# A change to a kernel

A Trainium2 kernel in raw Bass. Each change is traced through the code before it is run; then its result is given, and at the end why.

## The inputs

From the reference program:

~~~python
D_MODEL = 1024
BATCH = 1
SEQ = 1024
DEPTH = 2
DEC_BATCH = 8
DEC_SEQ = 8
PAST_LEN = 4096
PAGE_SIZE = 128
HEAD_DIM = 64
A_HEADS = 8
A_KV_HEADS = 2
A_GROUP = A_HEADS // A_KV_HEADS
A_WINDOW = 128
A_Q = A_HEADS * HEAD_DIM
A_KV = A_KV_HEADS * HEAD_DIM
B_WIDTH = D_MODEL // 2
CONV_WIDTH = 3
C_WIDTH = D_MODEL // 2
POOL_WINDOWS = (2, 4, 8, 16)
C_GROUPS = len(POOL_WINDOWS)
C_GROUP_WIDTH = C_WIDTH // C_GROUPS
POOL_MAX = max(POOL_WINDOWS)
D_HEADS = 8
D_QKV = D_HEADS * HEAD_DIM
D_BRANCHES = ((128, 1), (512, 4), (2048, 16))
D_WINDOW_MAX = max(w for w, _ in D_BRANCHES)
EVEN_IN = A_Q + 2 * A_KV + 3 * B_WIDTH
EVEN_MIX = A_Q + B_WIDTH
ODD_IN = C_WIDTH + 3 * D_QKV
ODD_MIX = C_WIDTH + D_QKV
D_MLP = 4 * D_MODEL
N_EVEN = (DEPTH + 1) // 2
N_ODD = DEPTH // 2
DEEPNORM_ALPHA = (2 * DEPTH) ** 0.25
DEEPNORM_BETA = (8 * DEPTH) ** -0.25
LN_EPS = 1e-5
kernel_name = "hybrid_swa_conv_pool_dilated_step"
~~~

The reference program's inputs, by name, type and shape:

~~~text
x_prompt: float32 [1, 1024, 1024]
x_sample: float32 [8, 8, 1024]
cache_a_k: float32 [1, 8, 128, 2, 64]
cache_a_v: float32 [1, 8, 128, 2, 64]
state_b_conv: float32 [1, 8, 2, 512]
state_c_pool: float32 [1, 8, 15, 512]
cache_d_k: float32 [1, 8, 2048, 8, 64]
cache_d_v: float32 [1, 8, 2048, 8, 64]
even_w_in: float32 [1, 1024, 2304]
even_b_in: float32 [1, 2304]
a_sinks: float32 [1, 8]
b_conv_w: float32 [1, 3, 512]
even_w_out: float32 [1, 1024, 1024]
even_b_out: float32 [1, 1024]
odd_w_in: float32 [1, 1024, 2048]
odd_b_in: float32 [1, 2048]
c_w_group: float32 [1, 4, 128, 128]
c_scale: float32 [1, 512]
odd_w_out: float32 [1, 1024, 1024]
odd_b_out: float32 [1, 1024]
mlp_w1: float32 [2, 1024, 4096]
mlp_w2: float32 [2, 4096, 1024]
ln1_g: float32 [2, 1024]
ln1_b: float32 [2, 1024]
ln2_g: float32 [2, 1024]
ln2_b: float32 [2, 1024]
~~~

## The kernel

This version passes the check below. Parts that the changes do not touch are left out, as marked.

~~~python
import numpy as np
import concourse.bass as bass
from concourse import mybir
from contextlib import ExitStack
P = 128
D_MODEL, SEQ, DEC_BATCH, DEC_SEQ = 1024, 1024, 8, 8
NS = DEC_BATCH * DEC_SEQ
NT = SEQ + NS
KC = D_MODEL // P
HD = 64
A_HEADS, A_WINDOW = 8, 128
B_WIDTH, CONV_W = 512, 3
D_HEADS = 8
D_BRANCHES = ((128, 1), (512, 4), (2048, 16))
D_WINDOW = 2048
# ... lines 16 to 20 left out
NEG = -1.0e30
N_HB = 8
# ... lines 23 to 25 left out
EVEN_IN, EVEN_OUT, MLP_TILES, ODD_IN, ODD_OUT = 18, 8, 64, 16, 8
# ... lines 27 to 29 left out
T_OIN = T_MLP[0] + MLP_TILES
T_OOUT = T_OIN + ODD_IN
W_TILES = T_MLP[1] + MLP_TILES
NSLOT = 4
NRAW = 2
C_EBIN = 0
C_CONV = C_EBIN + EVEN_IN
C_EBOUT = C_CONV + CONV_W * 4
C_OBIN = C_EBOUT + KC
C_CSCALE = C_OBIN + ODD_IN
C_OBOUT = C_CSCALE + 4
C_LNG = C_OBOUT + KC
C_LNB = C_LNG + 4 * KC
# ... lines 43 to 45 left out
U_MLP = (U_EOUT + 3 * EVEN_OUT, U_EOUT + 3 * EVEN_OUT + N_HB * 24 + 3 * ODD_IN + 12 + 3 * ODD_OUT)
U_OIN = U_MLP[0] + N_HB * 24
U_OOUT = U_OIN + 3 * ODD_IN + 12
H_UNITS = 12 * N_HB
XS_IN, XS_MIX0, XS_LN0, XS_LN1, XS_MIX1, XS_LN2 = 0, 3, 6, 30, 54, 57
# ... lines 51 to 56 stand in the diff
    return U_EIN + 12 * s + (8 + j + 1 if s < 4 else 4 + j + 1)
def build(nc, io):
    F32, F32R = mybir.dt.float32, mybir.dt.float32r
    ALU, ACT, AX = mybir.AluOpType, mybir.ActivationFunctionType, mybir.AxisListType
    ctx = ExitStack()
    with ctx:
        place = [nc.sbuf_base + (-nc.sbuf_base) % 64]
        def at(name, shape, dtype, offset):
            return nc.alloc_sbuf_tensor_at(name, shape, dtype, offset=offset)
# ... lines 66 to 69 left out
        def small(name, shape):
            n = 4
            for s in shape[1:]:
                n *= s
            return at(name, shape, F32, room(n))
        R = KC * NT * 4
        o_xr, o_hr, o_xs = room(R), room(R), room(2 * R)
        o_ws, o_wr, o_scr = room(NSLOT * 8192), room(NRAW * 4096), room(18432)
# ... lines 78 to 80 left out
        Y = at("Y", [P, KC, NT], F32, o_hr)
# ... lines 82 to 95 left out
        BAS = at("BAS", [P, 4, 192], F32, q + 30016)
        QS = at("QS", [P, DEC_BATCH, 4, DEC_SEQ], F32, q + 33088)
        SMA = at("SMA", [P, 4, 256], F32, o_scr)
        PTA = at("PTA", [P, 8, P], F32, o_scr + 4096)
        OTA = at("OTA", [P, 4, P], F32, o_scr + 8192)
        BA = at("BA", [P, 2, 4, 256], F32, o_scr + 10240)
        VT0 = at("VT0", [P, 2, 384], F32, o_scr)
        KTD = at("KTD", [P, 4, NT], F32, o_xr)
        VD = at("VD", [P, 8, 512], F32, o_xr + R // 2)
        PA = at("PA", [P, 16 + SEQ], F32, o_scr)
        PB = at("PB", [P, 16 + SEQ], F32, o_scr + 4160)
        PO = at("PO", [P, NT], F32, o_scr + 8320)
        SA = at("SA", [P, DEC_BATCH, 23], F32, o_scr + 12672)
        SB = at("SB", [P, DEC_BATCH, 23], F32, o_scr + 13408)
        VT1 = at("VT1", [P, 2, 384], F32, o_scr + 14144)
        TH = at("TH", [P, 2, SEQ], F32, o_xs)
        SMD = at("SMD", [P, 2, SEQ], F32, o_xs + 8192)
        PTD = at("PTD", [P, 2, 8, P], F32, o_xs + 16384)
# ... lines 114 to 125 stand in the diff
        RC = small("RC", [P, 4, 16])
        CS = small("CS", [P, 4, DEC_BATCH, 2 + DEC_SEQ])
        BCO = small("BCO", [P, 4, 2])
        KN = small("KN", [NS, 512])
        VN = small("VN", [NS, 512])
        US = small("US", [P, 4, DEC_BATCH, POOL_HIST + DEC_SEQ])
        UO = small("UO", [P, 4, POOL_HIST])
        BNS = small("BNS", [P, 12])
        MV = small("MV", [P, 2])
        VE = small("VE", [P, 1])
        SD = small("SD", [P, 1])
# ... lines 137 to 142 stand in the diff
        SUM = small("SUM", [P, 2, 4])
        RD = small("RD", [P, 2, 4])
        GW = small("GW", [P, 4, P])
        assert place[0] <= nc.sbuf_top, (place[0], nc.sbuf_top)
        PS = ctx.enter_context(nc.psum_tensor("PS", [P, 8, 512], F32))
        FT = PS[:, 0:2, :].rearrange("p a b -> p (a b)")
        def bank(b, n=512):
            return PS[:, b, 0:n]
        def sem(name):
            return ctx.enter_context(nc.semaphore(name))
        x_in = [sem(f"x_in{g}") for g in range(3)]
        xr_in = [[sem(f"xr{l}_in{g}") for g in range(3)] for l in range(2)]
        spilled = sem("spilled")
        ident_in, cols_in, kca_in, biasa_in = sem("ident_in"), sem("cols_in"), sem("kca_in"), sem("biasa_in")
        states_in, qs_ready, bas_in, vca_in = sem("states_in"), sem("qs_ready"), sem("bas_in"), sem("vca_in")
        w_in = [sem(f"w_in{r}") for r in range(NRAW)]
        w_hi, w_split = sem("w_hi"), sem("w_split")
        p_mm, p_evac = sem("p_mm"), sem("p_evac")
        h_mm, h_evac, h_sq, hid_hi, hid_ready = sem("h_mm"), sem("h_evac"), sem("h_sq"), sem("hid_hi"), sem("hid_ready")
        x_hi, x_split, x_scaled = sem("x_hi"), sem("x_split"), sem("x_scaled")
        ft_mm, ve_ready, std_ready, zn_ready = sem("ft_mm"), sem("ve_ready"), sem("std_ready"), sem("zn_ready")
        bt_mm, b_evac, b_hi = sem("bt_mm"), sem("b_evac"), sem("b_hi")
        dve_link, vt_mm, vt_evac = sem("dve_link"), sem("vt_mm"), sem("vt_evac")
        kn_mm, kn_evac = sem("kn_mm"), sem("kn_evac")
        kct_mm, kct_evac = sem("kct_mm"), sem("kct_evac")
        sa_mm, sa_max, sa_exp, sa_prob, pta_mm, pta_evac = (sem("sa_mm"), sem("sa_max"), sem("sa_exp"),
                                                            sem("sa_prob"), sem("pta_mm"), sem("pta_evac"))
        oa_mm, oa_evac, ota_mm, ota_evac = sem("oa_mm"), sem("oa_evac"), sem("ota_mm"), sem("ota_evac")
        th_in = [sem("th_in0"), sem("th_in1")]
        sd_mm, sd_max, sd_exp, ptd_mm, ptd_evac = sem("sd_mm"), sem("sd_max"), sem("sd_exp"), sem("ptd_mm"), sem("ptd_evac")
        od_mm, od_evac = sem("od_mm"), sem("od_evac")
        ks_in, vs_in, bs_in = sem("ks_in"), sem("vs_in"), sem("bs_in")
        ktc_mm, ktc_evac, qbd_ready, ss_mm, ss_max, ss_exp, ss_prob = (
# ... lines 176 to 181 stand in the diff
        def tile_rows(t):
            return NS if t == N_TILES - 1 else P
        def job_a(n):
            qb, half = divmod(n, 2)
            if n == N_JOBS_A - 1:
                return 192, 2, 0
            return (P, 1, 0) if qb == 0 else (2 * P, 2, (qb - 1) * P)
        def pieces_d(m):
            nk = m % 8 + 1
            return [(k, min(4, nk - k)) for k in range(0, nk, 4)]
        piece_base = [0]
# ... lines 193 to 198 stand in the diff
            def weight(t, first=0):
                if t >= NRAW:
                    sp.wait_ge(w_split, t - NRAW + 1)
                sp.dma_start(WR[:, t % NRAW, :], io["w"][t, :, :]).then_inc(w_in[t % NRAW], 16)
            def weight_loop(i, t0, j):
                t = 8 * i + (t0 + j)
                sp.wait_ge(w_split, t - NRAW + 1)
                sp.dma_start(WR[:, (t0 + j) % NRAW, :],
                             io["w"][bass.ds(t, 1), :, :].rearrange("a p n -> (a p) n")).then_inc(w_in[(t0 + j) % NRAW], 16)
            for t in range(2):
                weight(t)
            for g, (c0, gw) in enumerate(GROUP):
# ... lines 211 to 214 left out
            sp.wait_ge(p_evac, U_EOUT)
            sp.wait_ge(kn_evac, 1)
            sp.wait_ge(bco_ready, 4)
            sp.dma_start(io["a_k"][:, :], KTA[:, SEQ - A_WINDOW:SEQ]).then_inc(stored_a, 16)
            sp.dma_start(io["a_v"][:, :], VA[:, 7, :]).then_inc(stored_a, 16)
            for b in range(DEC_BATCH):
                rows = slice(b * DEC_SEQ, (b + 1) * DEC_SEQ)
                sp.dma_start(io["a_ks"][b, A_WINDOW - DEC_SEQ:, :], KN[rows, 0:P]).then_inc(stored_a, 16)
                sp.dma_start(io["a_vs"][b, A_WINDOW - DEC_SEQ:, :], VA[rows, 8, :]).then_inc(stored_a, 16)
            sp.dma_start(io["b_c"][:, :, :], BCO[:, :, :]).then_inc(stored_a, 16)
            for j in range(4):
                sp.dma_start(io["b_cs"][:, j, :, :], CS[:, j, :, DEC_SEQ:]).then_inc(stored_a, 16)
# ... lines 227 to 229 left out
            for t in range(T_EOUT + 6, T_MLP[0] + 4):
                weight(t)
            with sp.Fori(0, N_HB - 1) as i:
                for j in range(8):
                    weight_loop(i, T_MLP[0] + 4, j)
            for t in range(T_OIN - 4, T_OIN + 6):
                weight(t)
            for g, (c0, gw) in enumerate(GROUP):
                sp.wait_ge(x_scaled, 24 + 8 * (g + 1))
                sp.dma_start(io["spill"][:, :, c0:c0 + gw], X[:, :, c0:c0 + gw]).then_inc(spilled, 16)
            for t in range(T_OIN + 6, T_OIN + ODD_IN):
                weight(t)
# ... lines 242 to 266 stand in the diff
            sp.dma_start(io["d_v"].rearrange("(t p) f -> p t f", p=P), VD[:, :, :]).then_inc(stored_d, 16)
            for b in range(DEC_BATCH):
                rows = slice(b * DEC_SEQ, (b + 1) * DEC_SEQ)
                sp.dma_start(io["d_ks"][b, D_WINDOW - DEC_SEQ:, :], KN[rows, :]).then_inc(stored_d, 16)
                sp.dma_start(io["d_vs"][b, D_WINDOW - DEC_SEQ:, :], VN[rows, :]).then_inc(stored_d, 16)
# ... lines 272 to 287 stand in the diff
                weight(t)
            with sp.Fori(0, N_HB - 1) as i:
                for j in range(8):
                    weight_loop(i, T_MLP[1] + 4, j)
            for t in range(W_TILES - 4, W_TILES):
                weight(t)
            for g, (c0, gw) in enumerate(GROUP):
# ... lines 295 to 305 stand in the diff
                pool.tensor_tensor(WS[:, slot, 1, :], WR[:, raw, :], WS[:, slot, 0, :].bitcast(F32),
                                   ALU.subtract).then_inc(w_split, 1)
            def one(t):
                split(t, t % NSLOT, t % NRAW)
                rest(t % NSLOT, t % NRAW, t + 1)
# ... lines 311 to 319 left out
            def mlp(l):
# ... lines 321 to 324 left out
                with pool.Fori(0, N_HB - 1) as i:
                    for j in range(8):
                        slot, raw = (t0 + j) % NSLOT, (t0 + j) % NRAW
# ... lines 328 to 351 left out
        def _(act):
# ... lines 353 to 373 left out
            def ln_weave(l, phase, quarter):
                if 0 <= phase - 2 <= 2 and quarter < 2:
                    g = phase - 2
                    c0, gw = GROUP[g]
                    for k in range(4 * quarter, 4 * quarter + 4):
                        n = 24 * l + 8 * g + k
                        act.wait_ge(bt_mm, n + 1)
                        act.activation(X[:, k, c0:c0 + gw], bank(2 + n % 2, gw), ACT.Identity,
                                       scale=col(C_LNG + KC * l + k), bias=col(C_LNB + KC * l + k)).then_inc(b_evac, 1)
# ... lines 383 to 385 left out
                if 0 <= phase - 1 <= 2 and quarter > 0:
                    n = 9 * l + 3 * (phase - 1) + quarter - 1
                    rows = tile_rows(3 * (phase - 1) + quarter - 1)
# ... lines 389 to 408 left out
            def a_exp(n):
                w, nk, k0 = job_a(n)
                act.wait_ge(sa_max, n + 1)
                act.activation(ES[:, :], DS[:, :], ACT.Exp)
                for c in range(4):
                    ins = act.activation(SMA[:, c, 0:w], SMA[:, c, 0:w], ACT.Exp, bias=NM[:, 0, c:c + 1],
                                         accum_out=SUM[:, 0, c:c + 1])
                ins.then_inc(sa_exp, 1)
            def a_pt(n):
                w, nk, k0 = job_a(n)
                act.wait_ge(pta_mm, n + 1)
                src = PS[:, 2:4, :].rearrange("p a (b f) -> p (a b) f", f=P)
                if n < N_JOBS_A - 1:
                    act.activation(PTA[:, 0:4 * nk, :], src[:, 0:4 * nk, :], ACT.Copy).then_inc(pta_evac, 1)
                else:
                    act.activation(PTA[:, 0:4, :], src[:, 0:4, :], ACT.Copy)
                    act.activation(PTA[0:NS, 4:8, :], src[0:NS, 4:8, :], ACT.Copy).then_inc(pta_evac, 1)
            def a_out(qb):
                act.wait_ge(ota_mm, qb + 1)
                act.activation(Y[:, 0:4, qb * P:qb * P + P], PS[:, 5, :].rearrange("p (c f) -> p c f", c=4),
                               ACT.Copy).then_inc(ota_evac, 1)
# ... lines 430 to 434 left out
            for quad in range(2):
                act.wait_ge(ota_mm, 9)
                for bb in range(4):
                    b = 4 * quad + bb
                    ins = act.activation(Y[:, 0:4, SEQ + 8 * b:SEQ + 8 * b + 8],
                                         PS[:, 5, P * quad + 32 * bb:P * quad + 32 * bb + 32].rearrange("p (c i) -> p c i", c=4),
                                         ACT.Copy)
                ins.then_inc(ota_evac, 1)
# ... lines 443 to 449 stand in the diff
                        n = 12 * i + (H_UNITS * l + u)
                        act.wait_ge(h_mm, n + 1)
                        act.activation(RT[:, u % 2, 0:gw], bank(4 + u % 2, gw), ACT.Relu).then_inc(h_evac, 1)
                        act.wait_ge(h_evac, n + 1)
                        if not (isinstance(n, int) and n < 2):
                            act.wait_ge(hid_ready, n - 1)
# ... lines 456 to 480 stand in the diff
            mlp(0, "cache_d_k", "d_ks")
            for g in range(2):
                for j in range(4):
                    ln_weave(1, 3 + g, j)
            for g in range(3):
                nt = 3 if g < 2 else 2
                for j in range(4):
                    v_evac(3 + 4 * g + j, g, VD[:, 3 * g:3 * g + nt, j * P:j * P + P], VN[0:NS, j * P:j * P + P])
            act.wait_ge(kn_mm, 2)
            act.activation(KN[:, :], PS[0:NS, 3, :], ACT.Copy).then_inc(kn_evac, 1)
            def d_exp(m):
                w = P * (m % 8 + 1)
# ... lines 493 to 513 stand in the diff
                act.activation(QBD[HD:P, s, :, DEC_SEQ:2 * DEC_SEQ], Y[HD:P, 4:8, SEQ + 8 * b:SEQ + 8 * b + 8],
# ... lines 515 to 534 stand in the diff
            for phase in (3, 4):
                for j in range(4):
                    ln_weave(3, phase, j)
        @block.vector
        def _(dve):
            links = [0]
            def link(ins):
                links[0] += 1
                ins.then_inc(dve_link, 1)
                dve.wait_ge(dve_link, links[0])
            def split_low(stage, src):
                for g, (c0, gw) in enumerate(GROUP):
# ... lines 547 to 587 left out
            def ein_evac(t, g, u):
                c0, gw = GROUP[g]
                ps = taken(u)[:, 0:gw]
                bias = col(C_EBIN + t)
# ... lines 592 to 601 left out
                else:
# ... lines 603 to 606 left out
                    elif kind == 1:
# ... lines 608 to 617 left out
                        for out, taps in parts:
                            link(dve.tensor_scalar(out, taps[0], col(C_CONV + j), None, ALU.mult))
                            for i in (1, 2):
                                ins = dve.scalar_tensor_tensor(out=out, in0=taps[i], scalar=col(C_CONV + 4 * i + j),
# ... lines 622 to 629 left out
            def a_scores(n):
                w, nk, k0 = job_a(n)
# ... lines 632 to 737 left out
            def oin_evac(s, g, j, u):
                c0, gw = GROUP[g]
                ps = taken(u)[:, 0:gw]
                bias = col(C_OBIN + 4 * s + j)
# ... lines 742 to 756 left out
            def pooled(c):
# ... lines 758 to 760 left out
                u, src, dst, step = Y[:, c, 0:SEQ], PA, PB, 2
# ... lines 762 to 764 left out
                while step < w:
                    link(dve.tensor_tensor(dst[:, 16:16 + SEQ], src[:, 16:16 + SEQ], src[:, 16 - step:16 - step + SEQ], ALU.add))
                    src, dst, step = dst, src, 2 * step
# ... lines 768 to 771 left out
                us, src, dst, step, lo = US[:, c, :, :], SA, SB, 2, 1
                link(dve.tensor_tensor(SA[:, :, 1:], us[:, :, 1:], us[:, :, :-1], ALU.add))
                while step < w:
                    lo += step
                    link(dve.tensor_tensor(dst[:, :, lo:], src[:, :, lo:], src[:, :, lo - step:23 - step], ALU.add))
                    src, dst, step = dst, src, 2 * step
                dve.scalar_tensor_tensor(out=PO[:, SEQ:NT].rearrange("p (b i) -> p b i", b=DEC_BATCH),
                                         in0=src[:, :, POOL_HIST:], scalar=1.0 / w, in1=us[:, :, POOL_HIST:],
                                         op0=ALU.mult, op1=ALU.subtract).then_inc(po_ready, 1)
            def group_evac(c, u0):
                for g, (c0, gw) in enumerate(GROUP):
                    dve.wait_ge(p_mm, u0 + g + 1)
                    dve.tensor_scalar(Y[:, c, c0:c0 + gw], taken(u0 + g)[:, 0:gw], col(C_CSCALE + c), None, ALU.mult)\
                       .then_inc(p_evac, 1)
# ... lines 786 to 792 left out
            link(dve.memset(PB[:, 0:16], 0.0))
# ... lines 794 to 800 left out
            group_evac(3, U_OIN + 57)
            def d_scores(m):
                h, qb = divmod(m, 8)
                w = P * (qb + 1)
# ... lines 805 to 811 stand in the diff
                dve.tensor_scalar(NM[:, m % 2, 0:1], MX[:, m % 2, 0:1], -1.0, None, ALU.mult).then_inc(sd_max, 1)
            def d_output(m):
                h, qb = divmod(m, 8)
                dve.wait_ge(sd_exp, m + 1)
                link(dve.reciprocal(RD[:, m % 2, 0:1], SUM[:, m % 2, 0:1]))
# ... lines 817 to 857 stand in the diff
            mlp(1)
            for phase in (3, 4):
                for j in range(4):
                    ln_weave(3, phase, j)
        @block.tensor
        def _(pe):
            def product(out, slot, off, nk, src, g, done):
                c0, gw = GROUP[g]
                n = 0
                for k in range(nk):
                    for a, b in ((0, 0), (1, 0), (0, 1)):
                        last = pe.matmul(out[:, 0:gw], WS[:, slot, a, (off + k) * P:(off + k + 1) * P],
                                         src[:, b, k, c0:c0 + gw], start=(n == 0), stop=(n == 3 * nk - 1))
                        n += 1
                last.then_inc(done, 1)
            def unit(u, t, g):
                if g == 0:
                    pe.wait_ge(w_split, t + 1)
                if u >= 2:
                    pe.wait_ge(p_evac, u - 1)
# ... lines 878 to 927 left out
            def a_scores(n):
                w, nk, k0 = job_a(n)
                qb, half = divmod(n, 2)
                lo = half * HD
# ... lines 932 to 940 left out
                else:
                    pe.wait_ge(kct_evac, 2)
                    pe.wait_ge(qs_ready, 1)
                    for half in range(2):
                        lo = half * HD
                        for b in range(DEC_BATCH):
                            rows = 32 * (b % 4)
# ... lines 948 to 1039 left out
            def hidden_super(l, i, weave, done):
                t0 = T_MLP[l]
                for g in range(3):
                    if weave is not None:
                        pe.wait_ge(x_split, XS_LN[2 * l] + 8 * (g + 1))
                    for j in range(4):
                        u = 4 * g + j
                        n = 12 * i + (H_UNITS * l + u)
                        if g == 0:
                            pe.wait_ge(w_split, 8 * i + (t0 + j + 1))
                        if not (isinstance(n, int) and n < 2):
                            pe.wait_ge(h_evac, n - 1)
                        product(bank(4 + u % 2), (t0 + j) % NSLOT, 0, KC, XS, g, h_mm)
                        if weave is not None and g < 2:
                            ln_weave(weave, 3 + g, j, done)
# ... lines 1055 to 1083 left out
            for s in range(4):
                for g in range(3):
                    if s == 0:
                        pe.wait_ge(x_split, XS_LN1 + 8 * (g + 1))
                    for j in range(4):
# ... lines 1089 to 1092 left out
                        if s == 3 and n:
                            pg, pj = divmod(n - 1, 4)
                            pe.wait_ge(p_evac, U_OIN + 36 + 7 * pg + pj + 1)
# ... lines 1096 to 1098 left out
                if s == 2:
                    pe.wait_ge(p_evac, U_OIN + 36)
                    pe.wait_ge(b_evac, 48)
                    for c in range(4):
                        last = pe.transpose(PS[0:NS, 3, c * P:c * P + P], KTD[:, c, SEQ:NT], IDN[:, :])
                    last.then_inc(kn_mm, 1)
            pe.wait_ge(p_evac, U_OIN + 54)
            v_transpose(14, VT1[:, 1, :], GROUP[2][1])
            group_product(3, U_OIN + 57)
            def d_scores(m):
# ... lines 1109 to 1119 stand in the diff
                pe.wait_ge(sd_exp, m + 1)
                for e, (k, nk) in enumerate(pieces_d(m)):
                    n = piece_base[m] + e
# ... lines 1123 to 1214 stand in the diff
                for j in range(4):
                    ln_weave(3, phase, j, done)
def slopes(n):
    return 2.0 ** (-8.0 * np.arange(1, n + 1) / n)
def dilated(dist):
    n = sum(((dist >= 0) & (dist <= w) & (dist % d == 0)).astype(np.float64) for w, d in D_BRANCHES)
    return np.where(n > 0, np.log(np.maximum(n, 1)), NEG)
def tables():
# ... lines 1223 to 1231 left out
    for half in range(2):
        s = sl[4 * half + c][:, None]
        for quad in range(2):
            dist = A_WINDOW + i[:, None] - p[None, :]
            old = np.where((dist >= 0) & (dist <= A_WINDOW), -s * dist, NEG)
            nb, ni = np.arange(NS)[None, :] // 8, np.arange(NS)[None, :] % 8
# ... lines 1238 to 1245 left out
    rows = np.zeros((NB_D, P), int)
    for blk in range(8):
        rows[blk] = 16 * p + blk
# ... lines 1249 to 1252 left out
    nb, ni = np.arange(NS)[None, :] // 8, np.arange(NS)[None, :] % 8
# ... lines 1254 to 1258 left out
def kernel(x_prompt, x_sample, cache_a_k, cache_a_v, state_b_conv, state_c_pool, cache_d_k, cache_d_v,
# ... lines 1260 to 1264 left out
    A = np.asarray
    B = DEC_BATCH
# ... lines 1267 to 1296 left out
    ins = dict(tables())
    ins.update(
# ... lines 1299 to 1302 left out
        cache_d_k=A(cache_d_k).reshape(B, D_WINDOW, 512), cache_d_v=A(cache_d_v).reshape(B, D_WINDOW, 512))
    ins = {k: np.ascontiguousarray(v) for k, v in ins.items()}
# ... lines 1305 to 1309 left out
    io = {k: nc.dram_tensor("in_" + k, v.shape, F32, kind="ExternalInput").ap() for k, v in ins.items()}
# ... lines 1311 to 1326 left out
~~~

## The check

Each version is built for the chip and then run in the instruction-level simulator with its race detector on. The run must end, and the outputs must be finite and agree with the reference within bounds. A version can fail by a data race, a semaphore race, a deadlock, NaN or inf, wrong values, a read of memory that it has not written, or a refusal by the build. The simulator fills memory that was never written with NaN and refuses most reads of bytes that still belong to an earlier tile.

## Change 1, to the kernel above

~~~diff
--- before.py
+++ after.py
@@ -51,6 +51,9 @@
 XS_LN = (XS_LN0, XS_LN1, XS_LN2)
 NB_D = 10
 KEYS_D = NB_D * P + NS
+COPY_PARTS = 12
+JOBS_D = 8 * D_HEADS
+PER_SEQ = JOBS_D // DEC_BATCH
 N_JOBS_A = 17
 def unit_done_ein(t):
     s, j = divmod(t, 4)
@@ -114,12 +117,12 @@
         OTD = at("OTD", [P, 8, P], F32, o_xs + 24576)
         KCD = at("KCD", [P, NB_D, 512], F32, o_xs + 28672)
         VCD = at("VCD", [P, NB_D, 512], F32, o_xs + 49152)
-        KTC = at("KTC", [P, 2, NB_D * P], F32, o_xs)
-        SMS = at("SMS", [P, KEYS_D], F32, o_xs + 10240)
-        PTS = at("PTS", [P, NB_D + 1, P], F32, o_xs + 15616)
-        BS = at("BS", [P, KEYS_D], F32, o_xs + 21248)
-        QBD = at("QBD", [P, 2, 4, 32], F32, o_xs + 26624)
-        BNEW = at("BNEW", [P, DEC_BATCH, NS], F32, o_scr)
+        KTC = at("KTC", [P, 4, 512], F32, o_wr)
+        SMS = at("SMS", [P, KEYS_D], F32, o_scr)
+        PTS = at("PTS", [P, NB_D + 1, P], F32, o_scr + 5376)
+        BS = at("BS", [P, KEYS_D], F32, o_scr + 11008)
+        BNEW = at("BNEW", [P, DEC_BATCH, NS], F32, o_scr + 16384)
+        QBD = at("QBD", [P, 2, 4, 32], F32, o_xr + 33792)
         IDN = small("IDN", [P, P])
         COLS = small("COLS", [P, N_COLS])
         SINK = small("SINK", [P, 12])
@@ -137,6 +140,7 @@
         RS = small("RS", [P, 1])
         NW = small("NW", [P, 1])
         MX = small("MX", [P, 2, 4])
+        MXS = small("MXS", [P, 3])
         NM = small("NM", [P, 2, 4])
         DS = small("DS", [P, 4])
         ES = small("ES", [P, 4])
@@ -176,6 +180,7 @@
             sem("ktc_mm"), sem("ktc_evac"), sem("qbd_ready"), sem("ss_mm"), sem("ss_max"), sem("ss_exp"), sem("ss_prob"))
         pts_mm, pts_evac, os_mm, os_evac = sem("pts_mm"), sem("pts_evac"), sem("os_mm"), sem("os_evac")
         bco_ready, uo_ready, qbd_zero, po_ready = sem("bco_ready"), sem("uo_ready"), sem("qbd_zero"), sem("po_ready")
+        ss_taken = sem("ss_taken")
         copied, stored_a, stored_d, stored_y = sem("copied"), sem("stored_a"), sem("stored_d"), sem("stored_y")
         def col(i, n=P):
             return COLS[0:n, i:i + 1]
@@ -193,6 +198,7 @@
         for m in range(64):
             extra = 2 if m % 16 == 15 else 0
             piece_base.append(piece_base[-1] + len(pieces_d(m)) + extra)
+        PIECES_S = (4, 4, 2)
         block = ctx.enter_context(nc.Block())
         @block.sync
         def _(sp):
@@ -242,25 +248,23 @@
             sp.wait_ge(p_mm, U_OIN + 36 + 18)
             for h in range(2):
                 sp.dma_start(TH[:, h, :], io["th"][h, :, :]).then_inc(th_in[h], 16)
+            for t in range(T_OOUT, T_OOUT + 2):
+                weight(t)
             def load_cache(dst, name, b, done):
                 far = io[name][b, :, :].rearrange("(a s) f -> a s f", s=16)
                 sp.dma_start(dst[:, 0:8, :], far[:, 0:8, :]).then_inc(done, 16)
                 for r in range(4):
                     sp.dma_start(dst[32 * r:32 * r + 32, 8:10, :], far[96:128, 8 + 2 * r:10 + 2 * r, :]).then_inc(done, 16)
             load_cache(KCD, "cache_d_k", 0, ks_in)
-            load_cache(VCD, "cache_d_v", 0, vs_in)
-            for t in range(T_OOUT, T_OOUT + 2):
+            for t in range(T_OOUT + 2, T_OOUT + 4):
                 weight(t)
-            for h in range(2, D_HEADS):
-                sp.wait_ge(sd_max, 8 * (h - 1))
-                sp.dma_start(TH[:, h % 2, :], io["th"][h, :, :]).then_inc(th_in[h % 2], 16)
-            for t in range(T_OOUT + 2, T_OOUT + 6):
-                weight(t)
-            sp.wait_ge(ptd_evac, piece_base[64])
-            sp.wait_ge(od_evac, 64)
+            sp.wait_ge(p_evac, U_OOUT)
+            sp.wait_ge(vt_mm, 15)
             sp.dma_start(BS[:, 0:NB_D * P], io["bs"][:, :]).then_inc(bs_in, 16)
             sp.dma_start(BNEW[:, :, :], io["bnew"][:, :, :]).then_inc(bs_in, 16)
+            load_cache(VCD, "cache_d_v", 0, vs_in)
             sp.wait_ge(kn_evac, 2)
+            sp.wait_ge(vt_evac, 15)
             sp.wait_ge(uo_ready, 4)
             for c in range(4):
                 sp.dma_start(io["d_k"][:, c, :], KTD[:, c, 0:SEQ]).then_inc(stored_d, 16)
@@ -272,16 +276,20 @@
             sp.dma_start(io["c_p"][:, :, :], UO[:, :, :]).then_inc(stored_d, 16)
             for c in range(4):
                 sp.dma_start(io["c_ps"][:, c, :, :], US[:, c, :, DEC_SEQ:]).then_inc(stored_d, 16)
-            for b in range(1, DEC_BATCH + 1):
-                if b < DEC_BATCH:
-                    sp.wait_ge(ktc_mm, 12 * b)
-                    load_cache(KCD, "cache_d_k", b, ks_in)
-                if b >= 2:
-                    sp.wait_ge(os_mm, b - 1)
-                    load_cache(VCD, "cache_d_v", b - 1, vs_in)
+            for b in range(1, DEC_BATCH):
+                sp.wait_ge(ktc_mm, 12 * b)
+                load_cache(KCD, "cache_d_k", b, ks_in)
+                h = b + 1
+                if h < D_HEADS:
+                    sp.wait_ge(sd_max, 8 * (h - 1))
+                    sp.dma_start(TH[:, h % 2, :], io["th"][h, :, :]).then_inc(th_in[h % 2], 16)
+                sp.wait_ge(os_mm, b)
+                load_cache(VCD, "cache_d_v", b, vs_in)
             sp.wait_ge(stored_d, 16 * 26)
             sp.wait_ge(os_evac, DEC_BATCH)
             sp.wait_ge(spilled, 48)
+            for t in range(T_OOUT + 4, T_OOUT + 6):
+                weight(t)
             for g, (c0, gw) in enumerate(GROUP):
                 sp.dma_start(X[:, :, c0:c0 + gw], io["spill"][:, :, c0:c0 + gw]).then_inc(xr_in[1][g], 16)
             for t in range(T_OOUT + 6, T_MLP[1] + 4):
@@ -295,11 +303,11 @@
                 sp.wait_ge(b_evac, 72 + 8 * (g + 1))
                 sp.dma_start(io["y"][:, :, c0:c0 + gw], X[:, :, c0:c0 + gw]).then_inc(stored_y, 16)
             sp.wait_ge(stored_y, 48)
-            sp.wait_ge(copied, 16 * 18)
+            sp.wait_ge(copied, 16 * (2 + 2 * N_HB * COPY_PARTS))
         @block.gpsimd
         def _(pool):
             def split(t, slot, raw):
-                pool.wait_ge(w_in[raw], 16 * (t // NRAW + 1) if isinstance(t, int) else t)
+                pool.wait_ge(w_in[raw], 16 * (t // NRAW + 1))
                 pool.tensor_copy(WS[:, slot, 0, :], WR[:, raw, :]).then_inc(w_hi, 1)
             def rest(slot, raw, hi):
                 pool.wait_ge(w_hi, hi)
@@ -443,7 +451,7 @@
             act.wait_ge(ota_evac, 10)
             act.wait_ge(p_evac, U_EOUT)
             split_high(1, Y)
-            def hidden_super(l, i, weave):
+            def hidden_super(l, i, weave, copy):
                 for g, (c0, gw) in enumerate(GROUP):
                     for j in range(4):
                         u = 4 * g + j
@@ -456,25 +464,26 @@
                         act.activation(ST[:, u % 2, 0:gw], RT[:, u % 2, 0:gw], ACT.Square).then_inc(h_sq, 1)
                         act.wait_ge(h_sq, n + 1)
                         act.activation(HID[:, 0, j, c0:c0 + gw], ST[:, u % 2, 0:gw], ACT.Copy).then_inc(hid_hi, 1)
+                        cache_copy(*copy, u)
                         if weave is not None and g < 2:
                             ln_weave(weave, 3 + g, j)
-            def cache_copy(name, out, b):
+            def cache_copy(name, out, b, part):
+                n = (D_WINDOW - DEC_SEQ) // COPY_PARTS
                 if isinstance(b, int):
-                    src, dst = io[name][b], io[out][b]
-                    act.dma_start(dst[0:D_WINDOW - DEC_SEQ, :], src[DEC_SEQ:, :]).then_inc(copied, 16)
-                else:
-                    src = io[name][bass.ds(b, 1), DEC_SEQ:, :].rearrange("a s f -> (a s) f")
-                    dst = io[out][bass.ds(b, 1), 0:D_WINDOW - DEC_SEQ, :].rearrange("a s f -> (a s) f")
-                    act.dma_start(dst, src).then_inc(copied, 16)
+                    src, dst = io[name][b:b + 1], io[out][b:b + 1]
+                else:
+                    src, dst = io[name][bass.ds(b, 1)], io[out][bass.ds(b, 1)]
+                src = src[:, DEC_SEQ + n * part:DEC_SEQ + n * (part + 1), :].rearrange("a s f -> a (s f)")
+                dst = dst[:, n * part:n * (part + 1), :].rearrange("a s f -> a (s f)")
+                act.dma_start(dst.rearrange("a (k f) -> (a k) f", k=16),
+                              src.rearrange("a (k f) -> (a k) f", k=16)).then_inc(copied, 16)
             def mlp(l, name, out):
                 for g in range(3):
                     for j in range(4):
                         ln_weave(2 * l, g, j)
-                hidden_super(l, 0, 2 * l)
+                hidden_super(l, 0, 2 * l, (name, out, N_HB - 1))
                 with act.Fori(0, N_HB - 1) as i:
-                    cache_copy(name, out, i)
-                    hidden_super(l, i + 1, None)
-                cache_copy(name, out, N_HB - 1)
+                    hidden_super(l, i + 1, None, (name, out, i))
                 for g in range(3):
                     for j in range(4):
                         ln_weave(2 * l + 1, g, j)
@@ -493,21 +502,6 @@
                 act.wait_ge(sd_max, m + 1)
                 act.activation(SMD[:, m % 2, 0:w], SMD[:, m % 2, 0:w], ACT.Exp, bias=NM[:, m % 2, 0:1],
                                accum_out=SUM[:, m % 2, 0:1]).then_inc(sd_exp, 1)
-            d_exp(0)
-            for m in range(64):
-                if m + 1 < 64:
-                    d_exp(m + 1)
-                for e, (k, nk) in enumerate(pieces_d(m)):
-                    n = piece_base[m] + e
-                    act.wait_ge(ptd_mm, n + 1)
-                    act.activation(PTD[:, m % 2, k:k + nk, :], PS[:, 4 + n % 2, 0:nk * P].rearrange("p (b f) -> p b f", f=P),
-                                   ACT.Copy).then_inc(ptd_evac, 1)
-                if m % 16 == 15:
-                    for e in range(2):
-                        n = piece_base[m + 1] - 2 + e
-                        act.wait_ge(ptd_mm, n + 1)
-                        act.activation(Y[:, 4 + m // 16, 512 * e:512 * e + 512], bank(4 + n % 2), ACT.Copy)\
-                           .then_inc(ptd_evac, 1)
             def q_block_diag(b):
                 s = b % 2
                 act.activation(QBD[0:HD, s, :, 0:DEC_SEQ], Y[0:HD, 4:8, SEQ + 8 * b:SEQ + 8 * b + 8], ACT.Copy)
@@ -515,20 +509,37 @@
                                ACT.Copy).then_inc(qbd_ready, 1)
             act.wait_ge(qbd_zero, 1)
             q_block_diag(0)
-            for b in range(DEC_BATCH):
-                if b + 1 < DEC_BATCH:
-                    q_block_diag(b + 1)
-                act.wait_ge(ss_max, b + 1)
-                act.activation(SMS[:, :], SMS[:, :], ACT.Exp, bias=NM[:, 0, 0:1], accum_out=SUM[:, 0, 0:1])\
-                   .then_inc(ss_exp, 1)
-                for e, nb in enumerate((4, 4, 2)):
-                    n = 3 * b + e
-                    act.wait_ge(pts_mm, n + 1)
-                    pb = PS[:, 5 + n % 2, :].rearrange("p (b f) -> p b f", f=P)
-                    ins = act.activation(PTS[:, 4 * e:4 * e + nb, :], pb[:, 0:nb, :], ACT.Copy)
-                    if e == 2:
-                        ins = act.activation(PTS[0:NS, NB_D, :], pb[0:NS, 2, :], ACT.Copy)
-                    ins.then_inc(pts_evac, 1)
+            d_exp(0)
+            for m in range(JOBS_D):
+                for e, (k, nk) in enumerate(pieces_d(m)):
+                    n = piece_base[m] + e
+                    act.wait_ge(ptd_mm, n + 1)
+                    act.activation(PTD[:, m % 2, k:k + nk, :], PS[:, 2 + n % 2, 0:nk * P].rearrange("p (b f) -> p b f", f=P),
+                                   ACT.Copy).then_inc(ptd_evac, 1)
+                if m + 1 < JOBS_D:
+                    d_exp(m + 1)
+                b, step = divmod(m, PER_SEQ)
+                if step == 6:
+                    act.wait_ge(ss_max, b + 1)
+                    act.activation(SMS[:, :], SMS[:, :], ACT.Exp, bias=NM[:, 0, 1:2], accum_out=SUM[:, 0, 1:2])\
+                       .then_inc(ss_exp, 1)
+                if step == 7:
+                    if b + 1 < DEC_BATCH:
+                        q_block_diag(b + 1)
+                    for e, nb in enumerate(PIECES_S):
+                        act.wait_ge(pts_mm, 3 * b + e + 1)
+                        pb = PS[:, 6 + e % 2, :].rearrange("p (b f) -> p b f", f=P)
+                        ins = act.activation(PTS[:, 4 * e:4 * e + nb, :], pb[:, 0:nb, :], ACT.Copy)
+                        if e == 2:
+                            ins = act.activation(PTS[0:NS, NB_D, :], pb[0:NS, 2, :], ACT.Copy)
+                        ins.then_inc(pts_evac, 1)
+                if m % 16 == 15:
+                    for e in range(2):
+                        n = piece_base[m + 1] - 2 + e
+                        act.wait_ge(ptd_mm, n + 1)
+                        act.activation(Y[:, 4 + m // 16, 512 * e:512 * e + 512], bank(2 + n % 2), ACT.Copy)\
+                           .then_inc(ptd_evac, 1)
+            act.wait_ge(ptd_evac, piece_base[JOBS_D])
             act.wait_ge(os_evac, DEC_BATCH)
             split_high(2, Y)
             mlp(1, "cache_d_v", "d_vs")
@@ -805,7 +816,7 @@
                 if qb == 0:
                     dve.wait_ge(th_in[h % 2], 16 * (h // 2 + 1))
                 dve.wait_ge(sd_mm, m + 1)
-                s = PS[:, 2 * (m % 2):2 * (m % 2) + 2, :].rearrange("p a b -> p (a b)")
+                s = PS[:, 0:2, :].rearrange("p a b -> p (a b)")
                 link(dve.tensor_tensor_reduce(out=SMD[:, m % 2, 0:w], in0=s[:, 0:w], in1=TH[:, h % 2, SEQ - w:SEQ],
                                               scale=1.0, scalar=NEG, op0=ALU.add, op1=ALU.max,
                                               accum_out=MX[:, m % 2, 0:1]))
@@ -817,41 +828,55 @@
                 dve.wait_ge(od_mm, m + 1)
                 if m % 16 == 0 and m:
                     dve.wait_ge(ptd_mm, piece_base[m])
-                dve.tensor_scalar(OTD[:, qb, (h % 2) * HD:(h % 2) * HD + HD], PS[:, 6 + m % 2, 0:HD],
+                dve.tensor_scalar(OTD[:, qb, (h % 2) * HD:(h % 2) * HD + HD], PS[:, 4, 0:HD],
                                   RD[:, m % 2, 0:1], None, ALU.mult).then_inc(od_evac, 1)
-            d_scores(0)
-            for m in range(64):
-                if m + 1 < 64:
-                    d_scores(m + 1)
-                d_output(m)
-            dve.wait_ge(ptd_evac, piece_base[64])
-            dve.memset(QBD[:, :, :, :], 0.0).then_inc(qbd_zero, 1)
-            dve.wait_ge(bs_in, 32)
-            def ktc_take(b):
-                for c in range(4):
-                    for e, nb in enumerate((4, 4, 2)):
-                        n = 12 * b + 3 * c + e
-                        dve.wait_ge(ktc_mm, n + 1)
-                        dve.tensor_copy(KTC[:, c % 2, 512 * e:512 * e + nb * P], bank(3 + n % 2, nb * P)).then_inc(ktc_evac, 1)
-            ktc_take(0)
-            for b in range(DEC_BATCH):
-                link(dve.tensor_copy(BS[:, NB_D * P:], BNEW[:, b, :]))
-                dve.wait_ge(ss_mm, b + 1)
-                if b:
-                    dve.wait_ge(pts_mm, 3 * b)
-                link(dve.tensor_tensor_reduce(out=SMS[:, :], in0=PS[:, 0:3, :].rearrange("p a b -> p (a b)")[:, 0:KEYS_D],
-                                              in1=BS[:, :], scale=1.0, scalar=NEG, op0=ALU.add, op1=ALU.max,
-                                              accum_out=MX[:, 0, 0:1]))
-                dve.tensor_scalar(NM[:, 0, 0:1], MX[:, 0, 0:1], -1.0, None, ALU.mult).then_inc(ss_max, 1)
+            def s_take(b, p):
+                if p and p % 4 == 0:
+                    s_scores(b, p // 4 - 1)
+                if p < 12:
+                    e, c = divmod(p, 4)
+                    n = 12 * b + p
+                    nb = PIECES_S[e]
+                    dve.wait_ge(ktc_mm, n + 1)
+                    dve.tensor_copy(KTC[:, n % 4, 0:nb * P], bank(6, nb * P)).then_inc(ktc_evac, 1)
+            def s_scores(b, e):
+                k0, k1 = 512 * e, min(512 * e + 512, KEYS_D)
+                if e == 2:
+                    link(dve.tensor_copy(BS[:, NB_D * P:], BNEW[:, b, :]))
+                dve.wait_ge(ss_mm, 3 * b + e + 1)
+                dve.tensor_tensor_reduce(out=SMS[:, k0:k1], in0=bank(5, k1 - k0), in1=BS[:, k0:k1], scale=1.0,
+                                         scalar=MXS[:, e - 1:e] if e else NEG, op0=ALU.add, op1=ALU.max,
+                                         accum_out=MXS[:, e:e + 1]).then_inc(ss_taken, 1)
+                dve.wait_ge(ss_taken, 3 * b + e + 1)
+                if e == 2:
+                    dve.tensor_scalar(NM[:, 0, 1:2], MXS[:, 2:3], -1.0, None, ALU.mult).then_inc(ss_max, 1)
+            def s_probs(b):
                 dve.wait_ge(ss_exp, b + 1)
-                link(dve.reciprocal(RD[:, 0, 0:1], SUM[:, 0, 0:1]))
-                dve.tensor_scalar(SMS[:, :], SMS[:, :], RD[:, 0, 0:1], None, ALU.mult).then_inc(ss_prob, 1)
-                if b + 1 < DEC_BATCH:
-                    ktc_take(b + 1)
+                link(dve.reciprocal(RD[:, 0, 1:2], SUM[:, 0, 1:2]))
+                dve.tensor_scalar(SMS[:, :], SMS[:, :], RD[:, 0, 1:2], None, ALU.mult).then_inc(ss_prob, 1)
+            def s_output(b):
                 dve.wait_ge(os_mm, b + 1)
                 o = PS[:, 7, 0:P].rearrange("p (c r) -> p c r", c=4)
                 dve.tensor_copy(Y[0:HD, 4:8, SEQ + 8 * b:SEQ + 8 * b + 8], o[0:HD, :, 0:DEC_SEQ])
                 dve.tensor_copy(Y[HD:P, 4:8, SEQ + 8 * b:SEQ + 8 * b + 8], o[HD:P, :, DEC_SEQ:2 * DEC_SEQ]).then_inc(os_evac, 1)
+            dve.memset(QBD[:, :, :, :], 0.0).then_inc(qbd_zero, 1)
+            d_scores(0)
+            dve.wait_ge(bs_in, 32)
+            dve.wait_ge(w_split, T_OOUT + 4)
+            for m in range(JOBS_D):
+                b, step = divmod(m, PER_SEQ)
+                if m + 1 < JOBS_D:
+                    d_scores(m + 1)
+                if step <= 6:
+                    s_take(b, 2 * step)
+                d_output(m)
+                if step < 6:
+                    s_take(b, 2 * step + 1)
+                if step == 6:
+                    s_probs(b)
+                if step == 3 and b:
+                    s_output(b - 1)
+            s_output(DEC_BATCH - 1)
             split_low(2, Y)
             for s in range(2):
                 out_super(1, s)
@@ -1109,11 +1134,11 @@
                 h, qb = divmod(m, 8)
                 w = P * (qb + 1)
                 lo = (h % 2) * HD
-                if m >= 2:
-                    pe.wait_ge(sd_max, m - 1)
+                if m:
+                    pe.wait_ge(sd_max, m)
                 for k0 in range(0, w, 512):
                     kw = min(512, w - k0)
-                    last = pe.matmul(bank(2 * (m % 2) + k0 // 512, kw), Y[lo:lo + HD, 4 + h // 2, qb * P:qb * P + P],
+                    last = pe.matmul(bank(k0 // 512, kw), Y[lo:lo + HD, 4 + h // 2, qb * P:qb * P + P],
                                      KTD[lo:lo + HD, h // 2, k0:k0 + kw], start=True, stop=True)
                 last.then_inc(sd_mm, 1)
             def d_transpose(m):
@@ -1123,92 +1148,103 @@
                     if n >= 2:
                         pe.wait_ge(ptd_evac, n - 1)
                     for kb in range(nk):
-                        last = pe.transpose(PS[:, 4 + n % 2, kb * P:kb * P + P], SMD[:, m % 2, (k + kb) * P:(k + kb + 1) * P],
+                        last = pe.transpose(PS[:, 2 + n % 2, kb * P:kb * P + P], SMD[:, m % 2, (k + kb) * P:(k + kb + 1) * P],
                                             IDN[:, :])
                     last.then_inc(ptd_mm, 1)
             def d_values(m):
                 h, qb = divmod(m, 8)
                 pe.wait_ge(ptd_evac, piece_base[m] + len(pieces_d(m)))
-                if m >= 2:
-                    pe.wait_ge(od_evac, m - 1)
+                if m:
+                    pe.wait_ge(od_evac, m)
                 for kb in range(qb + 1):
-                    last = pe.matmul(PS[:, 6 + m % 2, 0:HD], PTD[:, m % 2, kb, :], VD[:, kb, h * HD:h * HD + HD],
+                    last = pe.matmul(PS[:, 4, 0:HD], PTD[:, m % 2, kb, :], VD[:, kb, h * HD:h * HD + HD],
                                      start=(kb == 0), stop=(kb == qb))
                 last.then_inc(od_mm, 1)
+            def s_keys(b, p):
+                e, c = divmod(p, 4)
+                if p == 0:
+                    pe.wait_ge(ks_in, 80 * (b + 1))
+                    if b:
+                        pe.wait_ge(pts_evac, 3 * b)
+                if 12 * b + p:
+                    pe.wait_ge(ktc_evac, 12 * b + p)
+                for i in range(PIECES_S[e]):
+                    last = pe.transpose(PS[:, 6, i * P:i * P + P], KCD[:, 4 * e + i, c * P:c * P + P], IDN[:, :])
+                last.then_inc(ktc_mm, 1)
+            def s_scores(b, p):
+                e, c = divmod(p, 4)
+                n = 12 * b + p
+                pe.wait_ge(ktc_evac, n + 1)
+                if p == 0:
+                    pe.wait_ge(qbd_ready, b + 1)
+                if c == 0 and 3 * b + e:
+                    pe.wait_ge(ss_taken, 3 * b + e)
+                rows = slice(32 * c, 32 * c + 32)
+                kw = PIECES_S[e] * P
+                last = pe.matmul(PS[rows, 5, 0:kw], QBD[:, b % 2, c, :], KTC[:, n % 4, 0:kw], start=True, stop=True)
+                if e == 2:
+                    last = pe.matmul(PS[rows, 5, kw:kw + NS], QBD[:, b % 2, c, :], KTD[:, c, SEQ:NT], start=True, stop=True)
+                if c == 3:
+                    last.then_inc(ss_mm, 1)
+            def s_step(b, p):
+                if p:
+                    s_scores(b, p - 1)
+                if p < 12:
+                    s_keys(b, p)
+            def s_transpose(b, e):
+                if e == 0:
+                    pe.wait_ge(ss_prob, b + 1)
+                    if b:
+                        pe.wait_ge(os_evac, b)
+                if e == 2:
+                    pe.wait_ge(pts_evac, 3 * b + 1)
+                for i in range(PIECES_S[e]):
+                    last = pe.transpose(PS[:, 6 + e % 2, i * P:i * P + P], SMS[:, (4 * e + i) * P:(4 * e + i + 1) * P],
+                                        IDN[:, :])
+                if e == 2:
+                    last = pe.transpose(PS[0:NS, 6, 2 * P:3 * P], SMS[:, NB_D * P:], IDN[:, :])
+                last.then_inc(pts_mm, 1)
+            def s_values(b, c):
+                if c == 0:
+                    pe.wait_ge(pts_evac, 3 * b + 3)
+                    pe.wait_ge(vs_in, 80 * (b + 1))
+                o = PS[:, 7, 32 * c:32 * c + 16]
+                for i in range(NB_D):
+                    pe.matmul(o, VCD[:, i, c * P:c * P + P], PTS[:, i, 32 * c:32 * c + 16], start=(i == 0), stop=False)
+                last = pe.matmul(o, VN[:, c * P:c * P + P], PTS[0:NS, NB_D, 32 * c:32 * c + 16], start=False, stop=True)
+                if c == 3:
+                    last.then_inc(os_mm, 1)
             pe.wait_ge(p_evac, U_OOUT)
             pe.wait_ge(kn_evac, 2)
             pe.wait_ge(vt_evac, 15)
             d_scores(0)
-            d_scores(1)
-            for m in range(64):
+            for m in range(JOBS_D):
+                b, step = divmod(m, PER_SEQ)
                 d_transpose(m)
-                if m + 2 < 64:
-                    d_scores(m + 2)
+                if m + 1 < JOBS_D:
+                    d_scores(m + 1)
+                if step <= 6:
+                    s_step(b, 2 * step)
+                else:
+                    s_transpose(b, 0)
+                    s_transpose(b, 1)
                 d_values(m)
+                if step < 6:
+                    s_step(b, 2 * step + 1)
+                elif step == 7:
+                    s_transpose(b, 2)
+                if step < 4 and b:
+                    s_values(b - 1, step)
                 if m % 16 == 15:
                     pe.wait_ge(od_evac, m + 1)
                     for e in range(2):
                         n = piece_base[m + 1] - 2 + e
                         pe.wait_ge(ptd_evac, n - 1)
                         for t in range(4):
-                            last = pe.transpose(PS[:, 4 + n % 2, t * P:t * P + P], OTD[:, 4 * e + t, :], IDN[:, :])
+                            last = pe.transpose(PS[:, 2 + n % 2, t * P:t * P + P], OTD[:, 4 * e + t, :], IDN[:, :])
                         last.then_inc(ptd_mm, 1)
-            def s_keys(b, c):
-                if c == 0:
-                    pe.wait_ge(ks_in, 80 * (b + 1))
-                for e, nb in enumerate((4, 4, 2)):
-                    n = 12 * b + 3 * c + e
-                    if n >= 2:
-                        pe.wait_ge(ktc_evac, n - 1)
-                    for i in range(nb):
-                        last = pe.transpose(PS[:, 3 + n % 2, i * P:i * P + P], KCD[:, 4 * e + i, c * P:c * P + P], IDN[:, :])
-                    last.then_inc(ktc_mm, 1)
-            def s_scores(b, c):
-                pe.wait_ge(ktc_evac, 12 * b + 3 * c + 3)
-                if c == 0:
-                    pe.wait_ge(qbd_ready, b + 1)
-                    if b:
-                        pe.wait_ge(ss_max, b)
-                rows = slice(32 * c, 32 * c + 32)
-                for e, nb in enumerate((4, 4, 2)):
-                    pe.matmul(PS[rows, e, 0:nb * P], QBD[:, b % 2, c, :], KTC[:, c % 2, 512 * e:512 * e + nb * P],
-                              start=True, stop=True)
-                last = pe.matmul(PS[rows, 2, 2 * P:2 * P + NS], QBD[:, b % 2, c, :], KTD[:, c, SEQ:NT], start=True, stop=True)
-                if c == 3:
-                    last.then_inc(ss_mm, 1)
-            def s_keys_scores(b):
-                s_keys(b, 0)
-                for c in range(4):
-                    if c < 3:
-                        s_keys(b, c + 1)
-                    s_scores(b, c)
-            pe.wait_ge(ptd_evac, piece_base[64])
-            pe.wait_ge(od_evac, 64)
-            s_keys_scores(0)
-            for b in range(DEC_BATCH):
-                if b + 1 < DEC_BATCH:
-                    s_keys_scores(b + 1)
-                pe.wait_ge(ss_prob, b + 1)
-                for e, nb in enumerate((4, 4, 2)):
-                    n = 3 * b + e
-                    if n >= 2:
-                        pe.wait_ge(pts_evac, n - 1)
-                    for i in range(nb):
-                        last = pe.transpose(PS[:, 5 + n % 2, i * P:i * P + P], SMS[:, (4 * e + i) * P:(4 * e + i + 1) * P],
-                                            IDN[:, :])
-                    if e == 2:
-                        last = pe.transpose(PS[0:NS, 5 + n % 2, 2 * P:3 * P], SMS[:, NB_D * P:], IDN[:, :])
-                    last.then_inc(pts_mm, 1)
-                pe.wait_ge(pts_evac, 3 * b + 3)
-                pe.wait_ge(vs_in, 80 * (b + 1))
-                if b:
-                    pe.wait_ge(os_evac, b)
-                for c in range(4):
-                    o = PS[:, 7, 32 * c:32 * c + 16]
-                    for i in range(NB_D):
-                        pe.matmul(o, VCD[:, i, c * P:c * P + P], PTS[:, i, 32 * c:32 * c + 16], start=(i == 0), stop=False)
-                    last = pe.matmul(o, VN[:, c * P:c * P + P], PTS[0:NS, NB_D, 32 * c:32 * c + 16], start=False, stop=True)
-                last.then_inc(os_mm, 1)
+            for c in range(4):
+                s_values(DEC_BATCH - 1, c)
             pe.wait_ge(os_evac, DEC_BATCH)
             done = mlp(1, out_projection(1, T_OOUT, U_OOUT, XS_MIX1))
             for phase in (3, 4):
~~~

### Trace

1. The hunks, in order.
 - Constants `COPY_PARTS`, `JOBS_D` = 64 and `PER_SEQ` = 8.
 - Placement: `KTC` onto `o_wr`; `SMS`, `PTS`, `BS`, `BNEW` onto `o_scr`; `QBD` into the tail of `o_xr`. New small `MXS`, semaphore `ss_taken` and tuple `PIECES_S`.
 - sync: weight, cache, `TH`, `BS` loads reordered; the final `copied` count changes.
 - pool: the `isinstance` arm leaves `split`.
 - ACT: `cache_copy` cut into 12 parts; prompt and sample attention interleaved.
 - DVE: the same interleave, chunked score maxima through `MXS`.
 - PE: banks become 0-1 scores, 2-3 `ptd`, 4 values, 5 sample scores, 6 keys and probabilities, 7 probabilities and sample output.

2. Placement in bytes. `KTC` is 4·512·4 = 8192 = `NRAW * 4096`. `SMS` is 1344·4 = 5376; `PTS` 11·128·4 = 5632 ends at 11008; `BS` ends at 16384; `BNEW` 2048 ends at 18432, exactly `room(18432)`. R = 34816; `VD` ends at 17408 + 16384 = 33792, and `QBD`'s 1024 bytes end at 34816. Everything fits. `MXS` adds 12 bytes of data, a small growth.

3. Does `KTC` collide with raw weights in `WR`? Tiles T_OOUT to T_OOUT+3 go in first. DVE runs `dve.wait_ge(w_split, T_OOUT + 4)` before any `s_take`; `w_split` counts tiles, so tiles through T_OOUT+3 are split and `WR` is free. The next two loads follow `sp.wait_ge(os_evac, DEC_BATCH)`, after the last `KTC` read. Could `weight(T_OOUT + 5)` block the X reload behind it? It waits for `w_split` T_OOUT+4, which DVE already saw. Closed.

4. The scratch overlays. `BS` and `BNEW` cover parts of `PO`, `SA`, `SB`, `VT1`. SP waits `p_evac` U_OOUT (the group products after the last `po_ready`) and `vt_mm` 15 (the last transpose of `VT1`). `SMS` over `VT0`/`PA`/`PB` is written only after `ss_mm`, which PE gives after `vt_evac` 15. `PTS` is written after `pts_mm`. `QBD` lies over the end of X, already spilled if the `KTD` writes, on the same DVE queue, wait for it; those waits are in left-out lines. The X reload follows `os_evac` 8, after `d_values(63)` and the last use of `QBD`.

5. Cache buffers on SP. Iteration b waits `ktc_mm` 12b, loads `KCD`, waits `sd_max` 8b, loads `TH` head b+1, waits `os_mm` b, loads `VCD`. Slot h%2 with h = b+1 last held head b-1, whose jobs end at 8b: the right count. For b=1: `ktc_mm` 12 comes at m=5, `sd_max` 8 by DVE's m=6, `os_mm` 1 at m=11; `TH` head 2 is first needed by DVE in m=15. For b=6: head 7 needs `sd_max` 48 and is read for job 56. `ks_in` and `vs_in` reach 80(b+1); the next five DMAs start only after PE has passed its wait. No mixed increments.

6. Prompt jobs. PE writes banks 0-1 for m+1 after `sd_max` m+1. `d_transpose(m)` precedes `d_scores(m+1)`, so `SMD[(m+1)%2]` was read by transposes of m-1 before DVE's `sd_mm` wait opens. Bank 4 uses `od_evac` m; banks 2-3 use `ptd_evac` n-1. `SUM[m%2]` is rewritten after DVE's linked reciprocal of job m-2. At m=15 the order is evacuations, `d_exp(16)`, sample pieces, extra evacuations; PE issues `d_scores(16)`, sample transposes, then the extra transposes. The orders agree.

7. Sample keys and scores, b=0. p=0: PE transposes into bank 6, DVE copies to `KTC` slot 0. p=1: `s_scores(0,0)` waits `ktc_evac` 1, then `s_keys(0,1)` waits the same value. p=4: PE runs score 3, giving `ss_mm` 1, then key 4; DVE runs its score reduction first (`ss_mm` 1), then takes key 4. p=5: score 4 waits `ss_taken` 1, already given. p=12 at step 6 has only score 11, giving `ss_mm` 3. `KTC` slot n%4 is rewritten after `ktc_mm` n+1, issued after score n-1. No cycle.

8. Chunk widths: 512, 512 and 320; piece 2 fills 256 + 64 columns of bank 5. Its second `start=True` clears `has_written` bits but not data, as the Trainium skill's PSUM page states, and nothing accumulates further there. Banks 6 and 7 are likewise separated.

9. Is `MXS` read stale? The Trainium skill's Vector engine page warns that a `[P,1]` statistic feeding the next op reads stale without a semaphore. Here `dve.wait_ge(ss_taken, 3 * b + e + 1)` follows each reduction. The running maximum of column 2 then covers all 1344 keys. A `[P, 1]` scalar read per partition is an engine form the page describes; whether `tensor_tensor_reduce` takes it as initial value is not stated. It remains a small legality risk.

10. Softmax and output. At m=8b+6: DVE scores piece 2 before `d_output`, ACT exponentiates after `d_exp(m+1)`, DVE then runs `s_probs`; at m=8b+7 PE waits `ss_prob`. For bank 6, score 11 has seen `ktc_evac`; for bank 7, `os_evac` b. `s_transpose(b,2)` waits `pts_evac` 3b+1 and reuses bank 6. `s_keys(b+1,0)` waits `pts_evac` 3(b+1). `s_values(b,c)` runs in steps 0 to 3 of b+1; `s_output(b)` at the end of step 3 matches `os_mm`. For b=7 the values follow the loop and DVE calls `s_output(7)` after it. `PTS` is rewritten after `pts_mm`, later on PE than `s_values`.

11. `QBD`: `q_block_diag(b + 1)` runs after `ss_max` b+1, so slot (b+1)%2's readers for b-1 are finished. `Y` columns of b+1 are not yet overwritten, since `s_output` writes only finished sequences. The first build waits `qbd_zero`. Columns 1 of `NM`, `SUM`, `RD` are separate from the prompt's column 0.

12. `cache_copy`: 2040 / 12 = 170 rows, 87040 elements, 16 runs of 5440. Two MLPs · 8 sequences · 12 parts = 192; with 2 others 194, the new wait. Sequences 7, then 0 to 6, are covered; SP's last eight rows are disjoint.

13. `split` now always computes `16 * (t // NRAW + 1)`. Does the pool loop call it with a ready-made expression? That would give too high a wait. `one(t)` passes integers and is correct; the body of the `pool.Fori` is left out, so this stays open as a risk only.

14. Every printed wait pairs with a reachable increment, and no overlay or bank is reused unguarded. The riskiest access, `KTC` over `WR`, closes on `dve.wait_ge(w_split, T_OOUT + 4)`. The residual doubts are the unseen callers of `split` and the `MXS` scalar operand. The forecast is a pass.

Verdict before the run: it passes the check (chance of passing: 77 in 100).

### Result

The version passed the check.

## Why change 1 passed

A near version failed with a data race:

~~~text
RaceCondition: Single-core race (core 0)
READ(Y_52) without proper synchronization with prior op WRITE(Y_52) which is Activation instruction #889, but this READ is only synchronized with Activation instructions through #888.
Prior Instruction I-2343 : ACT Activation wait:S[ptd_mm]>=103 out=[dt.float32@Y_52_set+7616:[[8704, 128], [1, 512]]] in=[dt.float32@PS_set+1024:[[4096, 128], [1, 512]], 0, 1, 0] func=ActivationFunctionType.Copy  update:S[ptd_evac]++1
[cut]
~~~

From that version to this one:

~~~diff
--- before.py
+++ after.py
@@ -540,4 +540,5 @@
                         act.activation(Y[:, 4 + m // 16, 512 * e:512 * e + 512], bank(2 + n % 2), ACT.Copy)\
                            .then_inc(ptd_evac, 1)
+            act.wait_ge(ptd_evac, piece_base[JOBS_D])
             act.wait_ge(os_evac, DEC_BATCH)
             split_high(2, Y)
~~~

The easiest break is the hand-over of `Y` to the output projection. At m = 63 ACT writes `Y[:, 4 + m // 16, 512 * e:512 * e + 512]`, chunk 7, from banks 2 and 3, and `split_high(2, Y)` soon reads it. The old kernel waited `piece_base[64]` on PE, DVE and SP before the sample phase, so `os_evac` 8 implied those copies. The interleave removes the waits: the last sample needs `pts_evac`, `vs_in` and its own products, so `os_evac` 8 can arrive without the two final copies. `act.wait_ge(ptd_evac, piece_base[JOBS_D])` restores the order. Pieces are 12 per head, 96 in all, plus 8, so the count is 104.

The near version lacks only this line. Its message names the e = 0 copy: `ptd_mm` >= 103 gives n = 102, offset 7616 = 7·1088 is chunk 7, and the source is bank 2. The reader is synchronized only through #888, one short of #889. The reader is not named; likely it is `split_high` on ACT. On that reading, issue order on one engine does not order a read after a write; the message does not state the rule, but the one line that cures the race is a wait by ACT on its own copies. The Trainium skill's Vector engine page likewise says that AWS's compiler treats a same-engine read-after-write as needing a semaphore.

On a chip. No chip run of this version is shown, and a pass in the simulator leaves that open.

The trace in hindsight. The forecast was right, but no step reached the deciding point: nothing tests `Y` between the final `ptd_evac` copies and `split_high(2, Y)`. Step 6 follows those extra evacuations in order at m = 15 and stops there; step 14 picks `KTC` over `WR` as riskiest and does not mention the added wait. Recounted and sound: 34816 bytes for R, 80(b+1) per cache, 194 copies, 320 columns in the last piece. The pass settles, for the check, the `MXS` scalar operand of step 9 and the `split` callers of step 13. Step 4's spill order and step 12's two other copies rested on left-out lines.

To carry over. When two phases are interleaved and the waits between them go, check for each later reader, even on the writer's own engine, that a remaining wait covers the last write of each phase.
